# A change to a kernel

A Trainium2 kernel in raw Bass. Each change is traced through the code before it is run; then its result is given, and at the end why.

## The inputs

From the reference program:

~~~python
D_MODEL = 1024
BATCH = 1
SEQ = 512
DEPTH = 1
HEAD_DIM = 64
N_HEADS_NSA = 8
N_KV_NSA = 2
GROUP_NSA = N_HEADS_NSA // N_KV_NSA
N_HEADS_DIL = 8
ROPE_THETA = 500000.0
ROPE_DIM = HEAD_DIM // 4
CMP_BLOCK = 32
CMP_STRIDE = 16
CMP_HIDDEN = 256
SLC_BLOCK = 64
SLC_TOPK = 16
WIN_NSA = 512
DIL_CONFIGS = ((128, 1), (512, 4), (2048, 16))
BAND_BLOCK = 128
SLC_CHUNK = 64
N_EXPERTS = 32
TOP_K = 4
D_FF = D_MODEL
SWIGLU_LIMIT = 7.0
SWIGLU_ALPHA = 1.702
RMS_EPS = 1e-6
NEG_INF = -1e30
FORCE_SCORE = 1e9
Q_NSA = N_HEADS_NSA * HEAD_DIM
KV_NSA = N_KV_NSA * HEAD_DIM
Q_DIL = N_HEADS_DIL * HEAD_DIM
MIX_WIDTH = Q_NSA + Q_DIL
IN_WIDTHS = (Q_NSA, KV_NSA, KV_NSA, KV_NSA, KV_NSA, KV_NSA, KV_NSA, 3 * N_HEADS_NSA, Q_DIL, Q_DIL, Q_DIL)
IN_WIDTH = sum(IN_WIDTHS)
IN_SPLITS = tuple(int(s) for s in np.cumsum(IN_WIDTHS)[:-1])
SCALE = HEAD_DIM ** -0.5
kernel_name = "hybrid_nsa_dilated_moe_layer"
_drawn_inputs = setup_inputs
def setup_inputs(seed: int = 0) -> dict:
    key = jax.random.key(seed)
    ks = jax.random.split(key, 26)
    f32 = jnp.float32
    L = DEPTH
    def nrm(k, shape, scale):
        return jax.random.normal(k, shape, f32) * scale
    def gain(k, shape):
        return 1.0 + 0.05 * jax.random.normal(k, shape, f32)
    start = jax.random.randint(ks[2], (BATCH, 1), 0, 2048, jnp.int32)
    return {
        "x": nrm(ks[0], (BATCH, SEQ, D_MODEL), 1.0),
        "c": nrm(ks[1], (BATCH, D_MODEL), 1.0),
        "positions": start + jnp.arange(SEQ, dtype=jnp.int32)[None, :],
        "w_ada": nrm(ks[3], (L, D_MODEL, 6 * D_MODEL), D_MODEL ** -0.5),
        "b_ada": nrm(ks[4], (L, 6 * D_MODEL), 0.02),
        "g_pre_mix": gain(ks[5], (L, D_MODEL)),
        "g_post_mix": gain(ks[6], (L, D_MODEL)),
        "g_pre_ffn": gain(ks[7], (L, D_MODEL)),
        "g_post_ffn": gain(ks[8], (L, D_MODEL)),
        "w_in": nrm(ks[9], (L, D_MODEL, IN_WIDTH), D_MODEL ** -0.5),
        "cmp_pos": nrm(ks[10], (L, CMP_BLOCK, HEAD_DIM), 0.1),
        "w_cmp_k1": nrm(ks[11], (L, CMP_BLOCK * HEAD_DIM, CMP_HIDDEN), (CMP_BLOCK * HEAD_DIM) ** -0.5),
        "w_cmp_k2": nrm(ks[12], (L, CMP_HIDDEN, HEAD_DIM), CMP_HIDDEN ** -0.5),
        "w_cmp_v1": nrm(ks[13], (L, CMP_BLOCK * HEAD_DIM, CMP_HIDDEN), (CMP_BLOCK * HEAD_DIM) ** -0.5),
        "w_cmp_v2": nrm(ks[14], (L, CMP_HIDDEN, HEAD_DIM), CMP_HIDDEN ** -0.5),
        "g_out_nsa": gain(ks[15], (L, Q_NSA)),
        "g_out_dil": gain(ks[16], (L, Q_DIL)),
        "w_o": nrm(ks[17], (L, MIX_WIDTH, D_MODEL), MIX_WIDTH ** -0.5),
        "w_router": nrm(ks[18], (L, D_MODEL, N_EXPERTS), D_MODEL ** -0.5),
        "b_router": nrm(ks[19], (L, N_EXPERTS), 0.01),
        "w_up": nrm(ks[20], (L, N_EXPERTS, D_MODEL, 2 * D_FF), D_MODEL ** -0.5),
        "b_up": nrm(ks[21], (L, N_EXPERTS, 2 * D_FF), 0.02),
        "w_down": nrm(ks[22], (L, N_EXPERTS, D_FF, D_MODEL), D_FF ** -0.5),
        "b_down": nrm(ks[23], (L, N_EXPERTS, D_MODEL), 0.02),
    }
def setup_inputs(seed=0):
    import zlib
    import numpy as np
    out = dict(_drawn_inputs(seed))
    spreads = {}
    factors = {'b_up': 6.024, 'b_down': 8.0}
    for name, (base, spread) in spreads.items():
        noise = np.random.default_rng([zlib.crc32(name.encode()), seed]).standard_normal(out[name].shape)
        drawn = base * np.exp(spread * noise) if base else spread * noise
        out[name] = __import__('jax').numpy.asarray(drawn.astype(out[name].dtype))
    for name, factor in factors.items():
        out[name] = (out[name] * factor).astype(out[name].dtype)
    return out
~~~

## The kernel

This version passes the check below. Parts that the changes do not touch are left out, as marked.

~~~python
from contextlib import ExitStack
import numpy as np
import concourse.bass as bass
from concourse import mybir
ALU = mybir.AluOpType
ACT = mybir.ActivationFunctionType
AX = mybir.AxisListType
F32 = mybir.dt.float32
BF16 = mybir.dt.bfloat16
I32 = mybir.dt.int32
U32 = mybir.dt.uint32
P = 128
SEQ = 512
D = 1024
NT = SEQ // P
KT = D // P
HD = 64
N_EXP = 32
# ... lines 19 to 22 left out
SLOTS = 32
TILE = 4096
LIMIT = 7.0
ALPHA = 1.702
N_SLC, N_WIN, N_DIL = 0, 1, 2
MAGIC = 12582912.0
MAX_CH = 104
N_CYC = 10
N_PART = 4 * N_CYC + 2
C_ID, C_QUART, C_SEL4, C_KEEP = 0, 128, 129, 130
C_TRI, C_LOGM, C_CM, C_CV, C_US, C_INVF = 130, 258, 770, 898, 1026, 1154
C_PCOL, C_TOK, C_KEYC, C_THIRD, C_ORD, C_SPLIT, C_KEYR, C_I96, C_LESS, C_RANK, C_FOLD, C_ALL = 1163, 1164, 1165, 1166, 1167, 1168, 1169, 1201, 1306, 1308, 1340, 1372
# ... lines 35 to 50 left out
def shape_constants():
# ... lines 52 to 58 left out
        mult = (dist >= 0) * ((dist <= 128).astype(int) + (dist % 4 == 0) + (dist % 16 == 0))
# ... lines 60 to 71 left out
    first = np.where(np.arange(N_EXP) < 1, 65536.0, np.where(np.arange(N_EXP) < 2, 32768.0, 0.0))
    t[:, C_KEYR:C_KEYR + N_EXP] = (first - np.arange(N_EXP))[None]
    t[0:N_EXP, C_KEYC] = first - np.arange(N_EXP)
    t[:, C_I96:C_I96 + MAX_CH + 1] = np.arange(MAX_CH + 1)[None]
# ... lines 76 to 83 left out
def hybrid_layer(nc, a, out):
# ... lines 85 to 89 left out
    w_up = a["w_up"][0].rearrange("e (p z j) n -> z p e (j n)", p=P, z=4)
    w_up2 = a["w_up"][0].rearrange("e (p z j) n -> z p e (j n)", p=P, z=2)
# ... lines 92 to 94 left out
    xn2_d = nc.dram_tensor("xn2_rows", (4 * SEQ, D // 4), F32).ap()
    x2_d = nc.dram_tensor("x2_rows", (SEQ, D), F32).ap()
    acc_d = nc.dram_tensor("token_sums", (SEQ, D), F32).ap()
    bias_d = nc.dram_tensor("bias_parts", (N_EXP, 36, D // 4), BF16).ap()
    halves = acc_d.rearrange("s (h n) -> (s h) n", h=2)
    gbf_d = nc.dram_tensor("gain_row", (P, D), F32).ap()
    mod_d = nc.dram_tensor("mod_rows", (2, D), F32).ap()
    with ExitStack() as ctx:
        W_ALL = 53200
        arena = ctx.enter_context(nc.sbuf_tensor("arena", [P, W_ALL], F32))
# ... lines 105 to 107 left out
        def take(at, *shape, parts=P, dt=F32):
            n = int(np.prod(shape))
            v = arena[0:parts, at:at + (n if dt in (F32, I32, U32) else n // 2)]
            if dt != F32:
                v = v.bitcast(dt)
            if len(shape) > 1:
                names = "abcd"[:len(shape)]
                v = v.rearrange(f"p ({' '.join(names)}) -> p {' '.join(names)}",
                                **{k: s for k, s in zip(names[1:], shape[1:])})
            return v
        def bc(ap, axis, n):
            v = ap.unsqueeze(axis)
            shape = list(v.shape)
            shape[axis] = n
            return v.broadcast_to(shape)
        tiles = [[take((6 * (1 - par) + n) * TILE, *((2, 2 * D) if n < 4 else (4, D))) for n in range(6)]
                 for par in range(2)]
        PRE_AT, KEEP_AT = 10 * TILE, 12 * TILE
        stage = [take(0, NT, 512), take(2048, NT, 512)]
        xn = take(0, NT, D)
# ... lines 128 to 135 left out
        xs = take(36864, NT, D)
# ... lines 137 to 145 left out
        bias_f = take(4096, 3 * D // 4)
        bias_b = take(26624, 3, 3 * D // 4, dt=BF16)
        gbf = take(6144, D)
        cur = [KEEP_AT]
        def put(*shape, parts=P, dt=F32):
            n = int(np.prod(shape))
# ... lines 152 to 158 left out
        ctab = put(3 * N_PART + 1, parts=1, dt=I32)
        fin = put(20)
        c_act = fin[:, 0:KT]
        biasw = put(4, D // 4, dt=BF16)
        gidx_all, gk = put(MAX_CH, dt=I32), put(NT, TOP_K)
# ... lines 164 to 170 left out
        in_chunk = take(cur[0], 16, MAX_CH, dt=BF16)
        row_all = take(cur[0] + 8 * MAX_CH, MAX_CH, parts=SLOTS, dt=I32)
        gate_bits = take(cur[0] + 9 * MAX_CH, 24).bitcast(BF16).rearrange("p (m n) -> p m n", n=16)
        ybuf = put(D)[SLOTS:2 * SLOTS, :]
        gate_all = put(MAX_CH)
# ... lines 176 to 200 left out
        ROUTE_AT = PRE_AT + TILE
# ... lines 202 to 205 left out
        def const(at, n):
            return cf[:, at - C_KEEP:at - C_KEEP + n]
# ... lines 208 to 211 left out
        R_AT = cur[0]
        pbuf = put(4, 512)
        ptb = put(3, 512)
        yrow = [take(CF_AT, D), take(V_AT, D)]
        ygain = take(MOE_AT + 256, D)
# ... lines 217 to 240 left out
        prod = take(R_AT + 1280, 16, 32)
        flatk, chunk_of, slot_of = [take(R_AT + 1792 + 16 * n, 16) for n in range(3)]
        gsum, fold_of = take(R_AT + 1848, NT), take(R_AT + 2112, 16)
        in_slot_tok = xgT_words.bitcast(BF16).rearrange("p (n s) -> p n s", s=SLOTS)
        gate_left = take(R_AT + 2096, 16)
        picked = xg_in[0:32, 0:NT * MAX_CH // 2].bitcast(BF16).rearrange("p (i c) -> p i c", c=MAX_CH)
        FIN_AT = 0 * TILE
        acc_in, gained_y = take(FIN_AT, NT, D), take(FIN_AT + TILE, NT, D)
        result, squared = take(FIN_AT + 2 * TILE, NT, D), take(FIN_AT + 3 * TILE, D)
        x2fin, gbf_fin = take(FIN_AT + 4 * TILE, NT, D), take(FIN_AT + 5 * TILE, D)
        last_slots, last_y = take(FIN_AT + 3 * TILE + D, SEQ), take(FIN_AT + 3 * TILE + D + SEQ, D // 4)
        token_row = take(FIN_AT + 3 * TILE + 2 * D, SEQ, parts=SLOTS)
        last_row = take(FIN_AT + 3 * TILE + 3 * D, 1, parts=SLOTS)
# ... lines 254 to 294 left out
        bconst, repl_ready, bias_split, bias_out = [sem(n) for n in ("bconst", "repl_ready", "bias_split", "bias_out")]
# ... lines 296 to 299 left out
        xn_ready, tile_tr, ev_dve, ev_act = [sem(n) for n in ("xn_ready", "tile_tr", "ev_dve", "ev_act")]
        pj_ps, pj_ev, roped, tg_ps, tg_ev, ab_ready = [
            sem(n) for n in ("pj_ps", "pj_ev", "roped", "tg_ps", "tg_ev", "ab_ready")]
        blk_ready, hid_u, gel_in, gel_out, hid_ready, hid_tr, hid_sb, cv_ps, cv_sb = [
            sem(n) for n in ("blk_ready", "hid_u", "gel_in", "gel_out", "hid_ready", "hid_tr",
                             "hid_sb", "cv_ps", "cv_sb")]
        sc_ps, sc_in, sc_exp, pc_ready, pc_tr, pc_sb = [
            sem(n) for n in ("sc_ps", "sc_in", "sc_exp", "pc_ready", "pc_tr", "pc_sb")]
        qk_done, neg_ready, exp_done, scl_ready, scaled_act, scaled_pool = [
            sem(n) for n in ("qk_done", "neg_ready", "exp_done", "scl_ready", "scaled_act", "scaled_pool")]
        tr_done, pt_dve, pv_done, o_ev, o_sq = [
            sem(n) for n in ("tr_done", "pt_dve", "pv_done", "o_ev", "o_sq")]
        sq_added, osum_ps, orstd_ready, y_nsa, y_sum, yg_ready = [
            sem(n) for n in ("sq_added", "osum_ps", "orstd_ready", "y_nsa", "y_sum", "yg_ready")]
        diag_ready, diag_ps, wo_ps, x2_ready, x2_out, xn2_out, logit_ps, mask_ready, count_ps, ctab_ready = [
            sem(n) for n in ("diag_ready", "diag_ps", "wo_ps", "x2_ready", "x2_out", "xn2_out", "logit_ps",
                             "mask_ready", "count_ps", "ctab_ready")]
        gx_in, gx_out = sem("gx_in"), sem("gx_out")
        tile_in = [[sem(f"tile_in{par}{n}") for n in range(6)] for par in range(2)]
        tile_used = [sem(f"tile_used{n}") for n in range(6)]
# ... lines 320 to 326 stand in the diff
            sem(n) for n in ("pick_ready", "pick_ps", "idx_ready", "gathered", "xg_turned", "xgT_ready")]
        glu_ready, sig_ready, act_ready, y_ready, turn = [
            sem(n) for n in ("glu_ready", "sig_ready", "act_ready", "y_ready", "pool_turn")]
        actT_ready = [sem("actT_ready0"), sem("actT_ready1")]
        written, gate_ready, gate_ps, gate_sb, row_idx_moved, rows_zero, filled = [
# ... lines 332 to 338 stand in the diff
        fin_dve, gain_ready, row_sums, last_out, y_tail = [
            sem(n) for n in ("fin_dve", "gain_ready", "row_sums", "last_out", "y_tail")]
        x2_in = [sem(f"x2_in{i}") for i in range(NT)]
        PJ = {n: NT * n for n in range(6)}
        def pj_bank(t):
            return 4 + t if t < NT else t % 2
        GROUPS = [("qraw", j) for j in range(4)] + [("qrot", j) for j in range(4)] + \
                 [("dup", j) for j in range(6)] + [("kwin", j) for j in range(2)] + \
                 [("qdil", j) for j in range(4)] + [("kdil", j) for j in range(4)]
        at_group = {g: n for n, g in enumerate(GROUPS)}
        NORM_X, NORM_O = range(2)
        SQ_X, SQ_ALL = 4, 4 + 3 * NT
        def y_norm(i):
            return 3 + 2 * i, SQ_X + 3 * i + 2
        def h_norm(i):
            return 4 + 2 * i, SQ_X + 3 * i + 3
        NORM_ALL = 2 + 2 * NT
        ORD, NCH, FIRST = 0, N_PART, 2 * N_PART
        UP_ORDER = [(0, 0), (1, 0), (0, 1), (1, 1), (0, 2), (0, 3), (1, 2), (1, 3)]
        TILE_H, TILE_2 = 0, 8
# ... lines 359 to 364 left out
        def _(sp):
# ... lines 366 to 380 left out
            def load_rows():
                by_place = a["b_ada"][:, 3 * D:5 * D].rearrange("l (z p j) -> p (l z) j", z=2, p=P)
# ... lines 383 to 419 left out
                if (kind, m) == ("ada", 10):
                    sp.wait_ge(tg_ps, at_group[("dup", 5)] + 1)
                    sp.dma_start(wv_half[1], w_c1[1][:, 8:16, :]).then_inc(wv_in, 16)
            def load_tile(n, par, e):
                part = w_up[n] if n < 4 else w_dn[n - 4]
                src = part[:, bass.ds(e, 1)] if not isinstance(e, int) else part[:, e:e + 1]
                sp.dma_start(take((6 * (1 - par) + n) * TILE, TILE), src.rearrange("p e n -> p (e n)"))\
                  .then_inc(tile_in[par][n], 16)
            def load_bias(b4, e):
                src = bias_d[bass.ds(e, 1)] if not isinstance(e, int) else bias_d[e:e + 1]
                sp.dma_start(biasw[0:36, b4, :], src.rearrange("e r n -> (e r) n")).then_inc(biasw_in[b4], 16)
            sp.wait_ge(bconst, BCONST)
            fill = halves.rearrange("(r p) n -> p r n", p=P)
            for half in range(2):
                sp.dma_start(fill[:, 4 * half:4 * half + 4], bc(zero, 1, 4)).then_inc(filled, 16)
            sp.wait_ge(osum_ps, 1)
            load_tile(0, 1, 1)
# ... lines 437 to 442 stand in the diff
                    sp.dma_start(x2_d[i * P:(i + 1) * P, :], xs[:, i, :]).then_inc(x2_out, 16)
                sp.wait_ge(xn_ready, NT + i + 1)
                if i:
                    sp.wait_ge(xn2_out, 16 * i)
                sp.dma_start(xn2_d[4 * i * P:4 * (i + 1) * P, :].rearrange("(p h) n -> p (h n)", h=4), yrow[i % 2])\
                  .then_inc(xn2_out, 16)
                if i == NT - 1:
                    sp.wait_ge(x2_ready, NT)
                    sp.dma_start(x2_d[i * P:(i + 1) * P, :], xs[:, i, :]).then_inc(x2_out, 16)
# ... lines 452 to 457 stand in the diff
                    slot_used(at_ring[("wo", 1)])
                    load_tile(3, 1, 1)
            def of_place(table, q, lo, hi):
                return sp.value_load(ctab[0:1, bass.ds(q + table, 1)] if not isinstance(q, int)
                                     else ctab[0:1, q + table:q + table + 1], min_val=lo, max_val=hi)
            sp.wait_ge(bias_out, 96)
            sp.wait_ge(bconst, BCONST)
            load_bias(2, 1)
            load_bias(0, 0)
            sp.wait_ge(logit_ps, NT + 1)
# ... lines 468 to 480 stand in the diff
                used = of_place(FIRST, done, 1, MAX_CH)
                if par:
                    load_bias(slot, e)
                for n in (0, 1):
                    sp.wait_ge(tile_used[n], used)
                    load_tile(n, par, e)
                sp.wait_ge(tile_used[2], used)
                sp.wait_ge(tile_used[3], used)
                sp.dma_start(take((6 * (1 - par) + 2) * TILE, 2 * TILE), w_up2[1][:, bass.ds(e, 1)].rearrange("p e n -> p (e n)"))\
                  .then_inc(tile_in[par][3], 16)
                for n in (4, 5):
                    sp.wait_ge(tile_used[n], used)
                    if not par and n == 4:
                        load_bias(slot, e)
                    load_tile(n, par, e)
            with sp.Fori(0, N_CYC) as cyc:
                load_expert(cyc * 4 + 2, cyc * 4 + 1, 1, 1)
# ... lines 498 to 500 left out
            total = of_place(FIRST, N_PART, N_PART, MAX_CH - 3)
            sp.wait_ge(tile_used[5], of_place(FIRST, N_PART - 1, N_PART - 1, MAX_CH - 4))
            sp.dma_start(token_row, tokens).then_inc(filled, 16)
            sp.dma_start(gbf_fin, gbf_d).then_inc(x2_back, 16)
            sp.wait_ge(written, (total - 1) * 16 + FILLED)
# ... lines 506 to 514 left out
        def _(pool):
# ... lines 516 to 524 left out
            for part in range(3):
# ... lines 526 to 528 left out
                if part < 2:
                    pool.tensor_tensor(bias_f, bias_f, split, ALU.subtract).then_inc(bias_split, 1)
# ... lines 531 to 542 left out
            for dst, at, n in ((trib, C_TRI, P), (usb, C_US, P), (cm_b, C_CM, P),
                               (expb[:, 0:1], C_PCOL, 1)):
                pool.tensor_copy(dst, const(at, n)).then_inc(bconst, 1)
            pool.tensor_copy(ordb[:, 0:32], const(C_ORD, 1).broadcast_to([P, 32])).then_inc(bconst, 1)
            pool.tensor_copy(ordb[:, 32:33], const(C_SPLIT, 1)).then_inc(bconst, 1)
            pool.tensor_scalar(tokb[:, :, 0], const(C_TOK, 1).broadcast_to([P, NT]), -1.0, None, ALU.mult)\
# ... lines 549 to 551 left out
            pool.tensor_scalar(bsel.rearrange("p y g s -> p (y g) s"), bc(const(C_I96, 12), 2, SLOTS),
                               const(C_THIRD, 1), None, ALU.is_equal).then_inc(bconst, 1)
# ... lines 554 to 573 left out
            for i in range(NT):
                pool.tensor_scalar(repl[0:32, i].rearrange("p (g s) -> p g s", g=4), bc(ident[0:32, 0:32], 1, 4),
                                   4.0 * P * (NT - i) if i else 1.0, None, ALU.mult).then_inc(repl_ready, 1)
            pool.memset(xg_in, 0.0).then_inc(rows_zero, 1)
            pool.tensor_copy(idxs, const(C_PCOL, 1)[0:SLOTS]).then_inc(row_idx_moved, 1)
            pool.wait_ge(rows_zero, 1)
            pool.wait_ge(row_idx_moved, 1)
            def scatter(sums, rows):
                pool.indirect_dma_start(sums, bass.IndirectOffsetOnAxis(idxs, 0), rows, None,
                                        bounds_check=SEQ - 1, oob_is_err=False, compute_op=ALU.add).then_inc(written, 16)
            pool.wait_ge(filled, 32)
            scatter(halves, zero[0:SLOTS, :])
            pool.wait_ge(xn2_out, 16 * NT)
            def gather(rows):
                pool.indirect_dma_start(xg_in, None, xn2_d, bass.IndirectOffsetOnAxis(rows, 0),
                                         bounds_check=4 * SEQ - 1, oob_is_err=False).then_inc(gathered, 16)
            pool.wait_ge(written, FILLED)
            pool.wait_ge(idx_ready, 1)
            gather(idxf)
            pool.wait_ge(order_sb, GATES)
            gates = gk.rearrange("p i k -> p (i k)")
            pool.tensor_copy(gate_bits[:, 0], gates).then_inc(repl_ready, 1)
            pool.wait_ge(repl_ready, NT + 1)
            pool.tensor_tensor(gate_left, gates, gate_bits[:, 0], ALU.subtract).then_inc(repl_ready, 1)
            pool.wait_ge(repl_ready, NT + 2)
# ... lines 599 to 614 stand in the diff
                pool.wait_ge(xg_turned, c)
                gather(gidx_all[:, c:c + 1])
            pool.wait_ge(ctab_ready, 1)
            total = pool.value_load(ctab[0:1, FIRST + N_PART:FIRST + N_PART + 1], min_val=N_PART, max_val=MAX_CH - 3)
            def add_rows(c):
                pool.wait_ge(written, c * 16 + FILLED)
                pool.sem_inc(turn, 1)
                pool.tensor_copy(idxs, row_all[:, bass.ds(c, 1)]).then_inc(row_idx_moved, 1)
                pool.wait_ge(row_idx_moved, c + 2)
                pool.sem_inc(turn, 1)
                pool.wait_ge(y_ready, c + 2)
                pool.sem_inc(turn, 1)
                scatter(acc_d, ybuf)
            pool.wait_ge(idx_ready, 3)
            with pool.Fori(0, total - 1) as c:
                pool.wait_ge(gathered, c * 16 + 48)
                pool.sem_inc(turn, 1)
# ... lines 632 to 642 left out
        def _(act_e):
# ... lines 644 to 649 left out
            def square(src, col, before):
                act_e.activation(junk, src, ACT.Square, accum_out=st[:, 0, col:col + 1]).then_inc(sumsq, 1)
                act_e.wait_ge(sumsq, before + 1)
            act_e.wait_ge(c_in, 16)
            act_e.activation(ctmp[:, 0, :], cvec, ACT.Exp, scale=-1.0).then_inc(silu_e, 1)
            act_e.wait_ge(silu_ready, 1)
            act_e.wait_ge(x_in, 16 * NT)
            for i in range(NT):
                act_e.activation(xn[:, i, :], xs[:, i, :], ACT.Square, accum_out=st[:, 0, i:i + 1])\
                    .then_inc(sumsq, 1)
            root(NORM_X)
            for half in range(2):
                act_e.wait_ge(ab_ready, half + 1)
                for kt in (4 * half + 1, 4 * half + 3):
                    act_e.wait_ge(tile_tr, TILE_H + kt + 1)
                    act_e.activation(hT[:, kt, :], ps[:, TURN_BANK[kt], :], ACT.Identity, bias=ab1[:, 8 + kt:9 + kt],
                                     scale=ab1[:, kt:kt + 1]).then_inc(ev_act, 1)
            def proj_evac(n):
                for i in range(NT):
# ... lines 669 to 688 left out
                    elif n == 2:
# ... lines 690 to 694 left out
                        act_e.activation(sg[:, i, :], b[:, 256:280], ACT.Exp, scale=-1.0).then_inc(pj_ev, 1)
# ... lines 696 to 703 left out
            def gelu(i):
                if i == 2:
# ... lines 706 to 708 left out
                    act_e.activation(gel_e, gel_t, ACT.Exp, scale=-2.0 * float(np.sqrt(2.0 / np.pi)))\
                        .then_inc(gel_out, 1)
            def exps(u):
# ... lines 712 to 715 left out
                for i, at in rows:
                    for h in range(2):
                        n, pb = stat(u, i) + h, probs[:, u % 4, h, span(i, at)]
                        scores, sign = (pb, -1.0) if ty == N_DIL else (ps[:, (u + 1) % 2 * 2 + h, span(i, at)], 1.0)
                        ins = act_e.activation(pb, scores, ACT.Exp, scale=sign, bias=negm[:, n:n + 1],
                                               accum_out=lsum[:, n:n + 1])
                ins.then_inc(exp_done, 1)
            def scale_first(u):
                act_e.wait_ge(scl_ready, u + 1)
                for n, (i, at) in enumerate(units[u][2]):
                    pb = probs[:, u % 4, 0, span(i, at)]
                    ins = act_e.activation(pb, pb, ACT.Copy, scale=scl[:, u % 4, 2 * n:2 * n + 1])
                ins.then_inc(scaled_act, 1)
            def pair_squares(pr):
# ... lines 730 to 732 left out
                act_e.activation(osq[:, pr, :], ps[:, 6 + pr % 2, :], ACT.Square).then_inc(o_sq, 1)
# ... lines 734 to 767 left out
            for i in range(NT):
                for n in range(2):
                    t = 2 * i + n
                    half = yrow[i % 2][:, 512 * n:512 * (n + 1)]
                    act_e.wait_ge(wo_ps, 2 * t + 1)
                    if i >= 2 and n == 0:
                        act_e.wait_ge(xn2_out, 16 * (i - 1))
                    act_e.activation(half, ps[:, t % 2 * 2, :], ACT.Copy, scale=orstd[:, i:i + 1]).then_inc(y_nsa, 1)
                    act_e.wait_ge(y_sum, t + 1)
                    square(half, 4 * n + i, SQ_X + 3 * i + n)
                root_of(y_norm(i)[0], i)
                act_e.wait_ge(x2_ready, i + 1)
                act_e.activation(yrow[i % 2], xs[:, i, :], ACT.Square, accum_out=st[:, 5, i:i + 1]).then_inc(sumsq, 1)
                act_e.wait_ge(tile_tr, TILE_2 + 2 * i + 2)
                act_e.activation(hT[:, 4:8, i * P:(i + 1) * P], ps[:, 5, :].rearrange("p (k q) -> p k q", q=P), ACT.Copy)\
                    .then_inc(ev_act, 1)
                root_of(h_norm(i)[0], 4 + i)
            act_e.wait_ge(gx_in, 1)
            act_e.activation(gk, gk, ACT.Exp).then_inc(gx_out, 1)
# ... lines 787 to 792 stand in the diff
                .then_inc(picked_sb, 1)
            act_e.wait_ge(spread_ps, 1)
            act_e.activation(gidx_all, ps[:, 2, 0:MAX_CH], ACT.Identity, scale=-1.0, bias=ck[:, C_QUART:C_QUART + 1])\
                .then_inc(idx_ready, 1)
            act_e.wait_ge(gate_ps, 1)
            for g in range(4):
                ins = act_e.activation(gate_all[SLOTS * g:SLOTS * (g + 1)], ps[0:32, 6, 0:MAX_CH], ACT.Copy)
            ins.then_inc(gate_sb, 1)
            act_e.wait_ge(gate_sb, 1)
            def sigmoids(c):
                for y in range(2):
                    act_e.wait_ge(glu_ready, c * 2 + y + 1)
                    act_e.activation(sw_s[:, y], sw_g[:, y], ACT.Sigmoid, scale=ALPHA).then_inc(sig_ready, 1)
            sigmoids(0)
            with act_e.Fori(0, total - 1) as c:
                act_e.wait_ge(tile_used[5], c + 1)
                act_e.wait_ge(written, c * 16 + FILLED)
                act_e.sem_inc(act_turn, 1)
                for g in range(4):
                    rows = slice(SLOTS * g, SLOTS * (g + 1))
                    ins = act_e.activation(ybuf[:, 256 * g:256 * (g + 1)], ps[rows, 5, 0:256], ACT.Copy,
                                           scale=gate_all[rows, bass.ds(c, 1)])
# ... lines 815 to 817 left out
            for i in range(NT):
                act_e.wait_ge(row_sums, i + 1)
                act_e.activation(squared, acc_in[:, i, :], ACT.Square, accum_out=fin[:, i:i + 1]).then_inc(sumsq, 1)
                act_e.wait_ge(sumsq, SQ_ALL + i + 1)
            act_e.wait_ge(ms_ready, NORM_ALL + 1)
            act_e.activation(fin[:, 8:12], fin[:, 0:4], ACT.Sqrt, scale=1.0 / D, bias=fin[:, 19:20])
            act_e.activation(fin[:, 4:8], fin[:, 0:4], ACT.Identity, scale=1.0 / D, bias=fin[:, 19:20])\
                .then_inc(root_ready, 1)
        @block.vector
        def _(v):
            links = [0]
            def link(ins):
                links[0] += 1
                ins.then_inc(chain, 1)
                v.wait_ge(chain, links[0])
# ... lines 833 to 842 left out
            def rstd_of(place, sums, col):
                k, squares = place
# ... lines 845 to 848 left out
                v.tensor_scalar(ms, sums[0], 1.0 / D, EPS, ALU.mult, ALU.add).then_inc(ms_ready, 1)
# ... lines 850 to 861 left out
            v.tensor_copy(silu_c, bc(c_act, 2, 32)).then_inc(silu_ready, 1)
# ... lines 863 to 886 left out
            rstd(NORM_X, 4, D)
            for i in range(NT):
                v.tensor_scalar(xn[:, i, :], xs[:, i, :], st[:, 3, i:i + 1], None, ALU.mult).then_inc(xn_ready, 1)
            for half in range(2):
                lo = 4 * half
# ... lines 892 to 894 left out
                for at in (lo, 8 + lo):
# ... lines 896 to 898 left out
                link(v.scalar_tensor_tensor(out=ab1[:, lo:lo + 4], in0=modc[:, 8 + lo:12 + lo], scalar=1.0,
                                            in1=vt[:, 48 + lo:52 + lo], op0=ALU.add, op1=ALU.mult))
                v.tensor_copy(ab1[:, 8 + lo:12 + lo], modc[:, lo:lo + 4]).then_inc(ab_ready, 1)
                v.wait_ge(ab_ready, half + 1)
                for kt in (lo, lo + 2):
                    v.wait_ge(tile_tr, TILE_H + kt + 1)
# ... lines 905 to 909 left out
            link(v.tensor_tensor(ang, bc(posf, 2, 8), bc(const(C_INVF, 8), 1, NT), ALU.mult))
            C1, C2 = 6.28125, 0.00193500518798828125
            C3 = 2.0 * np.pi - C1 - C2
            for w, quarter in ((0, 0.0), (1, 0.25)):
                k = rk[:, w]
                link(v.tensor_scalar(k, ang, 1.0 / (2.0 * np.pi), quarter, ALU.mult, ALU.add))
                link(v.tensor_scalar(k, k, MAGIC, MAGIC, ALU.add, ALU.subtract))
# ... lines 917 to 926 left out
            def rope(view, n, heads_n):
                x1, x2 = view[:, :, :, 0:8], view[:, :, :, 8:16]
                cos, sin = bc(trig[:, 1], 2, heads_n), bc(trig[:, 0], 2, heads_n)
# ... lines 930 to 934 left out
                v.tensor_tensor(x1, tb[0], tb[1], ALU.subtract)
# ... lines 936 to 988 left out
            for q in range(4):
                src = bass.AP(kc.tensor, kc.offset + q * SEQ, [[kc.ap[0][0], P], [2, 16], [16, 31]])
                ins = v.tensor_tensor(blk[:, :, q, 0:31], src, bc(posT, 2, 31), ALU.add)
# ... lines 992 to 1023 left out
            for g in range(2):
                src = bc(hps[:, :, 64 + 32 * g:96 + 32 * g], 2, 4)
# ... lines 1026 to 1045 left out
            v.tensor_tensor(p_view, s_view, bc(m32, 2, 32), ALU.add).then_inc(sc_in, 1)
            gain_diag(0, 0, 2)
            def row_max(u):
# ... lines 1049 to 1052 left out
                for i, at in units[u][2]:
                    n = stat(u, i)
                    if units[u][0] == N_DIL:
                        for h in range(2):
                            ins = v.tensor_tensor_reduce(probs[:, u % 4, h, span(i, at)], ps[:, b + h, span(i, at)],
                                                         const(C_LOGM + (3 - i) * P, (i + 1) * P), -1.0, 3.0e38,
# ... lines 1059 to 1062 left out
            def sums(u):
                ty, pr, rows = units[u]
                v.wait_ge(exp_done, u + 1)
                first, width_s = stat(u, rows[0][0]), 2 * len(rows)
                ls = lsum[:, first:first + width_s]
# ... lines 1068 to 1089 left out
            def compressed_probs():
# ... lines 1091 to 1094 left out
                link(v.tensor_tensor(p_view, p_view, bc(g32, 2, 32), ALU.mult))
                valid = const(C_CV, P).rearrange("p (i c) -> p i c", c=32)
                p4 = p_cmp.rearrange("p i (h c) -> p i h c", c=32)
                v.tensor_tensor(p4, p4, bc(valid, 2, 8), ALU.mult).then_inc(pc_ready, 1)
# ... lines 1099 to 1129 left out
            v.tensor_tensor(wr, wr, bc(ab2[:, 0:8], 2, 32), ALU.mult).then_inc(order_sb, 1)
# ... lines 1131 to 1135 left out
            def route(i):
# ... lines 1137 to 1141 left out
                ins = v.tensor_tensor(gk[:, i, :], top8[:, i, 0:TOP_K], top8[:, i, 0:1].broadcast_to([P, TOP_K]),
                                      ALU.subtract)
# ... lines 1144 to 1147 left out
                link(v.tensor_tensor(mine, bc(const(C_I96, 32), 1, TOP_K), bc(eidx[:, i, :], 2, 32), ALU.is_equal))
# ... lines 1149 to 1152 left out
            for i in range(NT):
# ... lines 1154 to 1169 left out
                v.wait_ge(tile_tr, TILE_2 + 2 * i + 1)
# ... lines 1171 to 1180 left out
            v.scalar_tensor_tensor(out=first_slot, in0=bc(const(C_RANK, SLOTS), 1, NT), scalar=float(2 * SEQ),
                                   in1=bc(first_at, 2, SLOTS), op0=ALU.add, op1=ALU.is_equal).then_inc(order_sb, 1)
            each = ps[0:32, 6, 32:33]
            v.scalar_tensor_tensor(out=key_r, in0=ps[0:32, 6, 0:32], scalar=32.0, in1=const(C_KEYR, 32)[0:32],
                                   op0=ALU.mult, op1=ALU.add)
            link(v.scalar_tensor_tensor(out=key_c, in0=each, scalar=32.0, in1=const(C_KEYC, 1)[0:32],
                                        op0=ALU.mult, op1=ALU.add))
            v.tensor_scalar(above, key_r, key_c, None, ALU.is_lt).then_inc(order_sb, 1)
            link(v.tensor_scalar(n_c, each, 1.0 / SLOTS, (SLOTS - 1.0) / SLOTS - 0.5 + 0.5 / SLOTS,
                                 ALU.mult, ALU.add))
            link(v.tensor_scalar(n_c, n_c, MAGIC, None, ALU.add))
            v.wait_ge(order_ps, RANK)
            v.tensor_scalar(at_rank, ps[0:32, 7, 0:32], const(C_PCOL, 1)[0:32], None, ALU.is_equal)\
                .then_inc(order_sb, 1)
            v.wait_ge(order_ps, FIRST_OUT)
            v.tensor_scalar(idxf, ps[:, 1, 0:1], ck[:, C_QUART:C_QUART + 1], ps[:, 1, 1:2], ALU.add, ALU.add)\
                .then_inc(idx_ready, 1)
            link(v.tensor_scalar(n_c, n_c, MAGIC, 1.0, ALU.subtract, ALU.max))
            link(v.tensor_scalar(less, n_c, const(C_LESS, 1)[0:32], const(C_LESS + 1, 1)[0:32], ALU.mult, ALU.add))
            link(v.tensor_scalar(less, less, MAGIC, MAGIC, ALU.add, ALU.subtract))
# ... lines 1201 to 1208 left out
            v.tensor_scalar(later2, starts, at, 2.0, ALU.subtract, ALU.is_gt)
            v.tensor_scalar(next1, starts, at, -1.0, ALU.subtract, ALU.is_equal).then_inc(order_sb, 1)
            for n in range(2):
                v.tensor_scalar(at_pos[n], const(C_I96, N_PART)[0:32], at, 2.0 * n, ALU.subtract, ALU.is_equal)
                ins = v.tensor_scalar(before_pos[n][:, 0:N_PART + 1], const(C_I96, N_PART + 1)[0:32], at, 2.0 * n,
                                      ALU.subtract, ALU.is_gt)
            ins.then_inc(order_sb, 1)
            v.wait_ge(gx_out, 1)
            link(v.tensor_reduce(gsum, gk, AX.X, ALU.add))
            link(v.reciprocal(gsum, gsum))
            v.tensor_tensor(gk, gk, bc(gsum, 2, TOP_K), ALU.mult).then_inc(order_sb, 1)
            v.wait_ge(order_ps, OFF)
            link(v.tensor_scalar(turned_words[:, 0:96], ps[:, 7, 96:192], float(SLOTS), None, ALU.mult))
            v.wait_ge(order_ps, LISTS)
            v.tensor_copy(ctab, ps[0:1, 4, 0:3 * N_PART + 1]).then_inc(ctab_ready, 1)
            v.tensor_tensor(flat_e, in_expert, bc(off, 1, NT), ALU.add)
            link(v.tensor_tensor(over, in_expert, bc(first_n, 1, NT), ALU.is_ge))
            link(v.tensor_tensor(over, over, bc(jump, 1, NT), ALU.mult))
            link(v.tensor_tensor(flat_e, flat_e, over, ALU.add))
            link(v.tensor_tensor(prod.rearrange("p (i k) e -> p i k e", k=TOP_K), oh4, bc(flat_e, 2, TOP_K), ALU.mult))
# ... lines 1229 to 1240 stand in the diff
                v.tensor_tensor(in_slot_gate[m], in_slot, bc(gate_bits[:, m], 2, SLOTS), ALU.mult).then_inc(gate_ready, 1)
            def turn_rows(step):
                rows = xg_in.rearrange("p (r j) -> p j r", j=KT)
                v.transpose(turned, rows).then_inc(xg_turned, 1)
            def spread(step):
                step(v.tensor_tensor(turned, turned, bc(ab2[:, 0:8], 2, SLOTS), ALU.mult))
            def shift_rows():
                v.tensor_tensor(xgT, turned, bc(ab2[:, 8:16], 2, SLOTS), ALU.add).then_inc(xgT_ready, 1)
            v.wait_ge(gathered, 16)
            turn_rows(link)
            v.wait_ge(xg_turned, 1)
            spread(link)
            gate_slots(0)
            v.wait_ge(pick_ps, 1)
            shift_rows()
            v.wait_ge(y_ready, 1)
            gate_slots(1)
            v.wait_ge(spread_ps, 1)
            gate_slots(2)
            v.wait_ge(idx_ready, 2)
            v.tensor_scalar(row_all, ps[0:SLOTS, 2, 0:MAX_CH], -0.25, float(SEQ), ALU.mult, ALU.add).then_inc(idx_ready, 1)
            v.wait_ge(gate_ps, 1)
            v.wait_ge(ctab_ready, 1)
            total = v.value_load(ctab[0:1, FIRST + N_PART:FIRST + N_PART + 1], min_val=1, max_val=MAX_CH - 3)
# ... lines 1265 to 1304 left out
            for g in range(4):
                v.tensor_scalar(last_slots[SLOTS * g:SLOTS * (g + 1)], token_row, last_row, None, ALU.is_equal)
# ... lines 1307 to 1332 left out
        def _(pe):
# ... lines 1334 to 1368 left out
            def turn_tiles(part):
                for kt in part:
# ... lines 1371 to 1376 left out
                    ins.then_inc(tile_tr, 1)
# ... lines 1378 to 1440 left out
            def turn_groups(lo, hi):
                for g in range(lo, hi):
# ... lines 1443 to 1495 left out
            def compressed_scores():
# ... lines 1497 to 1499 left out
                for i in range(NT):
                    rhs = bc(cm_b[:, 32 * i:32 * (i + 1)], 1, 8)
# ... lines 1502 to 1563 left out
            def pv(u):
# ... lines 1565 to 1576 left out
                for i, at in rows:
                    for kb in range(i + 1):
                        for h in range(2):
# ... lines 1580 to 1582 left out
                            first = kb == 0 and (ty == N_DIL or ty == N_SLC and i == 0)
                            ins = pe.matmul(ps[64 * h:64 * h + 64, bank, i * P:(i + 1) * P], val,
                                            pT[:, u % 2, h, span(0, at + kb)], start=first,
# ... lines 1586 to 1611 left out
            def turn_x2(i):
# ... lines 1613 to 1616 left out
                else:
                    pe.wait_ge(order_sb, SCALED)
                for half in range(2):
                    for k in range(4):
                        ins = pe.transpose(ps[:, 4 + half, k * P:(k + 1) * P], xs[:, i, 4 * half + k:D:KT], ident)
                    ins.then_inc(tile_tr, 1)
# ... lines 1623 to 1668 left out
            pe.wait_ge(order_sb, FIRST_IN)
# ... lines 1670 to 1674 left out
            pe.wait_ge(order_sb, ABOVE)
            pe.matmul(ps[0:32, 7, 0:32], onesb[0:32, 0:32], above, start=True, stop=True).then_inc(order_ps, 1)
            keep_warm(1)
            pe.wait_ge(order_sb, AT_RANK)
            pe.matmul(ps[0:32, 7, 64:66], at_rank, ordb[0:32, 31:33], start=True, stop=True)
            pe.matmul(ps[0:32, 7, 32:64], ordb[0:32, 0:32], at_rank, start=True, stop=True).then_inc(order_ps, 1)
            keep_warm(8)
            pe.wait_ge(order_sb, LATER)
            pe.matmul(ps[:, 7, 96:128], n_b[0], later, start=True, stop=False)
            pe.matmul(ps[:, 7, 96:128], n_b[1], later2, start=False, stop=True)
            pe.matmul(ps[:, 7, 128:160], n_b[0], next1, start=True, stop=True)
            pe.matmul(ps[:, 7, 160:192], n_b[0], identb[0:32, 0:32], start=True, stop=True).then_inc(order_ps, 1)
            pe.wait_ge(order_sb, TABLES)
            pe.matmul(ps[0:1, 4, ORD:ORD + N_PART], expb[0:32, 0:1], at_pos[0], start=True, stop=True)
            for n in range(2):
                pe.matmul(ps[0:1, 4, NCH:NCH + N_PART], n_b[n][:, 0:1], at_pos[n], start=(n == 0), stop=(n == 1))
            for n in range(2):
                ins = pe.matmul(ps[0:1, 4, FIRST:FIRST + N_PART + 1], n_b[n][:, 0:1], before_pos[n][:, 0:N_PART + 1],
# ... lines 1693 to 1699 stand in the diff
                    pe.matmul(ps[0:32, 3, MAX_CH * i:MAX_CH * (i + 1)], in_slot[:, n, :], in_chunk[:, n, :],
                              start=(k == 0), stop=(k == TOP_K - 1))
            for n in range(16):
                ins = pe.matmul(ps[0:32, 3, 0:MAX_CH], in_slot_tok[:, n, :], in_chunk[:, n, :], start=(n == 0), stop=(n == 15))
            ins.then_inc(pick_ps, 1)
            def gate_products(m):
                pe.wait_ge(gate_ready, m + 1)
                for n in range(16):
                    ins = pe.matmul(ps[0:32, 6, 0:MAX_CH], in_slot_gate[m][:, n, :], in_chunk[:, n, :],
                                    start=(m == 0 and n == 0), stop=(m == 2 and n == 15))
                return ins
            gate_products(0)
            pe.wait_ge(picked_sb, 1)
            pe.wait_ge(repl_ready, NT)
            for i in range(NT):
# ... lines 1715 to 1731 stand in the diff
                        return ps[SLOTS * g:SLOTS * (g + 1), bank, 0:256]
# ... lines 1733 to 1739 stand in the diff
                                ins = pe.matmul(out_of(y, g), xgT[:, 2 * n + k, :],
                                                tiles[par][n][:, k, at:at + 256],
                                                start=(n == 0 and k == 0), stop=False)
                        if y:
                            ins.then_inc(tile_used[n], 1)
                        if n == 3:
                            pe.wait_ge(biasw_in[slot], bias_loads)
                            for g in range(4):
                                ins = pe.matmul(out_of(y, g), bsel[:, y, g, :], biasw[:, slot, :],
                                                start=False, stop=True)
                            ins.then_inc(up_ps[y], 1)
                    pe.wait_ge(y_ready, c + 1)
                    for g in range(4):
                        pe.matmul(out_of(5, g), bsel[:, 2, g, :], biasw[:, slot, :], start=True, stop=False)
                    for y in range(2):
                        pe.wait_ge(actT_ready[y], c + 1)
                        pe.wait_ge(tile_in[par][4 + y], loads)
                        for k in range(4):
                            for g in range(4):
                                ins = pe.matmul(out_of(5, g), actT[:, y, k, :],
                                                tiles[par][4 + y][:, k, 256 * g:256 * (g + 1)],
# ... lines 1761 to 1771 left out
            pe.wait_ge(idx_ready, 3)
# ... lines 1773 to 1780 left out
_INS = ["x", "c", "positions", "w_ada", "b_ada", "g_pre_mix", "g_post_mix", "g_pre_ffn", "g_post_ffn", "w_in",
        "cmp_pos", "w_cmp_k1", "w_cmp_k2", "w_cmp_v1", "w_cmp_v2", "g_out_nsa", "g_out_dil", "w_o", "w_router",
        "b_router", "w_up", "b_up", "w_down", "b_down"]
def kernel(**inputs):
# ... lines 1785 to 1792 left out
    out = nc.dram_tensor("out_y", (SEQ, D), F32, kind="ExternalOutput").ap()
    hybrid_layer(nc, args, out)
    r = _run(nc, [arrays], core_ids=[0])
    return np.asarray(r.results[0]["out_y"]).reshape(1, SEQ, D)
~~~

## The check

Each version is built for the chip and then run in the instruction-level simulator with its race detector on. The run must end, and the outputs must be finite and agree with the reference within bounds. A version can fail by a data race, a semaphore race, a deadlock, NaN or inf, wrong values, a read of memory that it has not written, or a refusal by the build. The simulator fills memory that was never written with NaN and refuses most reads of bytes that still belong to an earlier tile.

## Change 1, to the kernel above

~~~diff
--- before.py
+++ after.py
@@ -320,7 +320,7 @@
         gbf_out, x2_back, idx_moved, act_turn, picked_sb, spread_ps = [
             sem(n) for n in ("gbf_out", "x2_back", "idx_moved", "act_turn", "picked_sb", "spread_ps")]
         order_sb, order_ps = [sem(n) for n in ("order_sb", "order_ps")]
-        SCALED, FIRST_IN, ABOVE, AT_RANK, LATER, TABLES, GATES, PLACES = 1, 2, 3, 4, 5, 6, 7, 8
+        SCALED, FIRST_IN, ABOVE, AT_RANK, LATER, TABLES, GATES, PLACES, CHUNKS = 1, 2, 3, 4, 5, 6, 7, 8, 9
         FIRST_OUT, RANK, POS, OFF, LISTS = 1, 2, 3, 4, 5
         biasw_in = [sem(f"biasw_in{n}") for n in range(4)]
         pick_ready, pick_ps, idx_ready, gathered, xg_turned, xgT_ready = [
@@ -332,7 +332,8 @@
             sem(n) for n in ("written", "gate_ready", "gate_ps", "gate_sb", "row_idx_moved", "rows_zero", "filled")]
         FILLED = 16
         POOL_GAINS = 2
-        BIT_STEPS, SLOT_STEPS = 4, 9
+        BIT_STEPS = 4
+        BY_ACT = 4
         up_ps = [sem("up_ps0"), sem("up_ps1")]
         fin_in = [sem(f"fin_in{i}") for i in range(NT)]
         out_done, tail_chain = sem("out_done"), sem("tail_chain")
@@ -437,6 +438,9 @@
             load_tile(1, 1, 1)
             load_tile(4, 1, 1)
             load_tile(5, 1, 1)
+            def load_rows_of(lo, hi):
+                sp.dma_start(take((6 + 3) * TILE + lo * D, (hi - lo) * D), w_up[3][:, 0, lo * D:hi * D])\
+                  .then_inc(tile_in[0][3], 16)
             for i in range(NT):
                 if i < NT - 1:
                     sp.wait_ge(x2_ready, i + 1)
@@ -452,6 +456,10 @@
                 if i == 0:
                     load_tile(0, 0, 0)
                     load_tile(1, 0, 0)
+                if i in (1, 2):
+                    sp.wait_ge(tile_tr, TILE_2 + 2 * (i + 1))
+                    sp.wait_ge(x2_out, 16 * (i + 1))
+                    load_rows_of(i - 1 if i == 1 else i, i + 1)
                 if i == NT - 2:
                     slot_used(at_ring[("wo", 0)])
                     load_tile(2, 1, 1)
@@ -468,13 +476,13 @@
             load_tile(2, 0, 0)
             sp.wait_ge(tile_tr, TILE_2 + 2 * NT)
             sp.wait_ge(x2_out, 16 * NT)
-            load_tile(3, 0, 0)
+            load_rows_of(NT - 1, NT)
             sp.wait_ge(xn2_out, 16 * NT)
             sp.wait_ge(mask_ready, NT)
             load_tile(4, 0, 0)
             sp.wait_ge(ctab_ready, 1)
             sp.wait_ge(idx_ready, 1)
-            sp.wait_ge(pick_ready, 1)
+            sp.wait_ge(pick_ready, 2)
             load_tile(5, 0, 0)
             def load_expert(q, done, par, slot):
                 e = of_place(ORD, q, 0, N_EXP - 1)
@@ -599,16 +607,6 @@
             pool.tensor_copy(gate_bits[:, 1], gate_left).then_inc(repl_ready, 1)
             pool.wait_ge(repl_ready, NT + 3)
             pool.tensor_tensor(gate_bits[:, 2], gate_left, gate_bits[:, 1], ALU.subtract).then_inc(repl_ready, 1)
-            pool.wait_ge(order_sb, PLACES)
-            pool.tensor_scalar(slot_of, flatk, (0.5 + 2.0 ** -14) / SLOTS, MAGIC, ALU.mult, ALU.add).then_inc(repl_ready, 1)
-            pool.wait_ge(repl_ready, NT + BIT_STEPS + 1)
-            pool.tensor_scalar(slot_of, slot_of, MAGIC, 2.0 * SLOTS, ALU.subtract, ALU.mult).then_inc(repl_ready, 1)
-            pool.wait_ge(repl_ready, NT + BIT_STEPS + 2)
-            pool.tensor_tensor(slot_of, flatk, slot_of, ALU.subtract).then_inc(repl_ready, 1)
-            pool.wait_ge(repl_ready, NT + BIT_STEPS + 3)
-            pool.tensor_scalar(slot_of, slot_of, 0.5, None, ALU.add).then_inc(repl_ready, 1)
-            pool.wait_ge(repl_ready, NT + BIT_STEPS + 4)
-            pool.tensor_tensor(fold_of, slot_of, slot_of, ALU.mult).then_inc(repl_ready, 1)
             pool.wait_ge(idx_ready, 2)
             for c in (1, 2):
                 pool.wait_ge(gathered, 16 * c)
@@ -787,6 +785,15 @@
             act_e.activation(actT[:, 0, 0, 0:16], ab2, ACT.Sigmoid).then_inc(y_ready, 1)
             act_e.wait_ge(ctab_ready, 1)
             total = act_e.value_load(ctab[0:1, FIRST + N_PART:FIRST + N_PART + 1], min_val=1, max_val=MAX_CH - 3)
+            act_e.wait_ge(order_sb, CHUNKS)
+            apart = prod.rearrange("p n e -> p (n e)")[:, 0:BY_ACT * MAX_CH].rearrange("p (n c) -> p n c", c=MAX_CH)
+            for n in range(BY_ACT):
+                ins = act_e.activation(apart[:, n, :], const(C_I96, MAX_CH), ACT.Square, scale=-1.0,
+                                       bias=chunk_of[:, 16 - BY_ACT + n:17 - BY_ACT + n])
+            ins.then_inc(gx_out, 1)
+            act_e.wait_ge(gx_out, 2)
+            act_e.activation(in_chunk[:, 16 - BY_ACT:16], apart, ACT.Relu, scale=-1.0, bias=const(C_I96 + 1, 1))\
+                .then_inc(pick_ready, 1)
             act_e.wait_ge(pick_ps, 1)
             act_e.wait_ge(xg_turned, 1)
             act_e.activation(picked, ps[0:32, 3, 0:NT * MAX_CH].rearrange("p (i c) -> p i c", c=MAX_CH), ACT.Copy)\
@@ -1229,12 +1236,16 @@
             v.tensor_reduce(flatk, prod, AX.X, ALU.add).then_inc(order_sb, 1)
             v.wait_ge(order_sb, PLACES)
             link(v.tensor_scalar(chunk_of, flatk, 1.0 / SLOTS, 0.5 / SLOTS - 0.5, ALU.mult, ALU.add))
-            link(v.tensor_scalar(chunk_of, chunk_of, MAGIC, MAGIC, ALU.add, ALU.subtract))
+            v.tensor_scalar(chunk_of, chunk_of, MAGIC, MAGIC, ALU.add, ALU.subtract).then_inc(order_sb, 1)
+            link(v.tensor_scalar(slot_of, flatk, (0.5 + 2.0 ** -14) / SLOTS, MAGIC, ALU.mult, ALU.add))
+            link(v.tensor_scalar(slot_of, slot_of, MAGIC, 2.0 * SLOTS, ALU.subtract, ALU.mult))
+            link(v.scalar_tensor_tensor(out=slot_of, in0=flatk, scalar=0.5, in1=slot_of, op0=ALU.add, op1=ALU.subtract))
+            link(v.tensor_tensor(fold_of, slot_of, slot_of, ALU.mult))
+            v.wait_ge(order_sb, CHUNKS)
             chunks = const(C_I96, MAX_CH)
             v.wait_ge(written, FILLED)
             v.tensor_tensor(in_chunk[:, 0:12], bc(chunks, 1, 12), bc(chunk_of[:, 0:12], 2, MAX_CH), ALU.is_equal)
-            v.tensor_tensor(in_chunk[:, 12:16], bc(chunks, 1, 4), bc(chunk_of[:, 12:16], 2, MAX_CH), ALU.is_equal)
-            v.wait_ge(repl_ready, NT + SLOT_STEPS)
+            v.wait_ge(repl_ready, NT + BIT_STEPS)
             link(v.tensor_tensor(in_slot, bc(const(C_FOLD, SLOTS), 1, 16), bc(fold_of, 2, SLOTS), ALU.is_equal))
             v.tensor_scalar(in_slot_tok, in_slot, const(C_TOK, 1), None, ALU.mult).then_inc(pick_ready, 1)
             def gate_slots(m):
@@ -1693,7 +1704,7 @@
                                 start=(n == 0), stop=(n == 1))
             ins.then_inc(order_ps, 1)
             keep_warm(24)
-            pe.wait_ge(pick_ready, 1)
+            pe.wait_ge(pick_ready, 2)
             for i in range(1, NT):
                 for k in range(TOP_K):
                     n = TOP_K * (i - 1) + k
@@ -1715,17 +1726,20 @@
                 ins = pe.matmul(ps[:, 2, 0:MAX_CH], repl[0:32, i, :], picked[:, i, :], start=(i == 0),
                                 stop=(i == NT - 1))
             ins.then_inc(spread_ps, 1)
+            pe.wait_ge(idx_ready, 1)
+            pe.wait_ge(ctab_ready, 1)
+            chunks_0 = pe.value_load(ctab[0:1, NCH:NCH + 1], min_val=1, max_val=16)
+            first_0 = pe.value_load(ctab[0:1, FIRST:FIRST + 1], min_val=0, max_val=MAX_CH)
             gate_products(1)
             ins = gate_products(2)
             ins.then_inc(gate_ps, 1)
-            pe.wait_ge(idx_ready, 1)
-            pe.wait_ge(ctab_ready, 1)
             def part(q, par, slot, loads, bias_loads, with_third):
                 def of_part(table, lo, hi):
                     at = ctab[0:1, q + table:q + table + 1] if isinstance(q, int) else ctab[0:1, bass.ds(q + table, 1)]
                     return pe.value_load(at, min_val=lo, max_val=hi)
-                chunks = of_part(NCH, 1, 16)
-                first = of_part(FIRST, 0, MAX_CH)
+                known = isinstance(q, int) and q == 0
+                chunks = chunks_0 if known else of_part(NCH, 1, 16)
+                first = first_0 if known else of_part(FIRST, 0, MAX_CH)
                 with pe.Fori(0, chunks) as j:
                     c = first + j
                     def out_of(bank, g):
@@ -1733,7 +1747,8 @@
                     pe.wait_ge(xgT_ready, c + 1)
                     for y, n in UP_ORDER:
                         if y == 0:
-                            pe.wait_ge(tile_in[par][3 if n == 2 and with_third else n], loads)
+                            place = 3 if n == 2 and with_third else n
+                            pe.wait_ge(tile_in[par][place], loads + (32 if (par, place) == (0, 3) else 0))
                         for k in range(2):
                             for g in range(4):
                                 at = y * D + 256 * g
~~~

### Trace

1. The hunks, in order.
 - Constants: `CHUNKS` = 9 on `order_sb`. `SLOT_STEPS` goes, `BIT_STEPS` stays 4, and `BY_ACT` = 4 is new.
 - SP: `load_rows_of` splits the load of tile (par 0, n 3) into three DMAs on `tile_in[0][3]`. Two are issued inside the row loop.
 - SP: `pick_ready` wait becomes 2 before `load_tile(5, 0, 0)`.
 - Pool: the five `slot_of`/`fold_of` steps and the `order_sb, PLACES` wait are removed.
 - ACT: columns 12..15 of `in_chunk` are built through `apart`, a view of `prod`. New increments go to `gx_out` and `pick_ready`.
 - Vector: `chunk_of` now increments `order_sb`. The slot arithmetic moves here, the 12:16 compare goes, and the `repl_ready` wait shrinks.
 - PE: `pick_ready` wait becomes 2. Two table loads are hoisted for part 0, and the `tile_in[0][3]` threshold gains 32.

2. Shapes of the split load. The destination is `(6 + 3) * TILE` = 36864, the same words as `xs`, with 1024 words per row. At i=1, `lo` = 0 and `hi` = 2, which is 2048 words. At i=2, it is 2..3, and after the loop 3..4. Together they cover 0..4 once each. A `w_up` quarter has j = 1024/(128·4) = 2 rows of 2048, so 4096 words per partition. `w_up[3][:, 0, lo*D:hi*D]` has shape [128, (hi-lo)·1024] and matches `take`.

3. Can a row of `xs` still be in use when overwritten? The readers shown for row i are the `x2_d` store, the ACT square, the PE transposes and the normalisation behind `xn_ready`. At i=1, SP has passed `xn_ready` ≥ NT+2, so rows 0 and 1 are normalised. That result needs the ACT squares through the row's root. `tile_tr` ≥ TILE_2+4 covers both halves of the transposes for rows 0 and 1. `x2_out` ≥ 32 is the full count of the two stores issued so far, so both have finished reading. At i=2 the values are NT+3, TILE_2+6 and 48, again full. At the end, TILE_2+8 and 64 guard row 3. All shown readers are covered, although the normalisation lines themselves are left out.

4. Can the new SP waits block? ACT waits `tile_tr` ≥ TILE_2+2i+2 before `root_of(h_norm(i)[0], 4 + i)`, and normalised row i depends on that root. SP has already waited for that row's `xn_ready`, so the `tile_tr` wait is already met. The `x2_out` waits concern only DMAs already issued: rows 0 and 1 at i=1, and rows 0..2 at i=2. ACT at i=3 needs `xn2_out` ≥ 32, whose two stores were issued before the i=2 waits. No cycle forms.

5. Count on `tile_in[0][3]`. The first use had 16 and now has 48, and PE waits `loads + 32` = 48. A second load brings 64 and the wait becomes 32+32. Both n=3 and n=2 with the third-tile route give `place` = 3, so both get the offset. n=2 without it uses `tile_in[0][2]`. par 1 gets none. The Trainium skill's DMA page warns that DMAs sharing a semaphore make partial counts meaningless; here the only printed wait is for the full sum of all three. The next load follows `tile_used[2]` and `tile_used[3]`, so it cannot fill the count early.

6. The ACT arithmetic. `Square` with scale -1 and bias `chunk_of[:, 12+n]` gives (chunk − c)² for c in 0..103. `Relu` with scale -1 and bias `const(C_I96 + 1, 1)` = 1.0 gives 1 at equality and 0 otherwise, exact in bf16. Bias slices for n=0..3 are columns 12..15. `apart` takes 4·104 = 416 words of the 512 in `prod`: R_AT+1280 to R_AT+1696, ending before `chunk_of` at R_AT+1792. All operands are SBUF and legal for ACT.

7. Ordering around `apart`. The last shown reader of `prod` is the reduce to `flatk`, increment 8 of `order_sb`. Vector waits for it, then `chunk_of` makes 9. ACT waits 9, so both are finished. The Relu reads all four squares after `gx_out` ≥ 2: the Exp gave 1 and the last square gives 2, and ACT is strict FIFO. Vector's earlier `gx_out` wait of 1 can only be met by the Exp. Whether `in_slot` or the gate products alias `prod` sits in omitted lines.

8. Ordering around `in_chunk[:, 12:16]`. Vector waits `written, FILLED` before writing columns 0:12, which suggests that the zero rows read by the fills and first scatter alias this area. ACT has no such wait, and `order_sb` 9 is raised before Vector performs its own. Is that a race? `in_chunk` starts at cur[0]; each column set is 52 words, so ACT writes words 624..832 and Vector 0..624. The zero source is 512 words wide, by the shape of `halves`. If it begins at cur[0] it ends at 512, below ACT's words. Its definition is left out, so no overlap with ACT's part is shown. This stays the open risk.

9. The constants read by ACT: `C_I96 - C_KEEP` = 1071, above the 1024 words `yrow[0]` overwrites at CF_AT. Vector reads the same constants in the same phase. `load_tile(5, 0, 0)` now waits for both makers through `pick_ready` 2.

10. Moved slot arithmetic. The old form was flatk − r, then +0.5, then squared. The new form is (flatk + 0.5) − r, then squared, with r the same rounded multiple of 64. These small half-integers are exact in fp32. Each step has `link`, and `chunk_of` is guarded by `order_sb, CHUNKS` before its first read on Vector.

11. Semaphore counts after the Pool removal. `repl_ready` gets NT from `repl`, then copy, subtract, copy, subtract: NT+4 = NT+`BIT_STEPS`. Vector's wait therefore covers all three `gate_bits`. Pool goes on to `idx_ready` 2, which follows `spread_ps` and thus the picks, so the dropped PLACES wait is implied.

12. `pick_ready` comes once from ACT and once from Vector. Printed waits ask for 2 only, so increment order does not matter. ACT needs `order_sb` 9 from Vector; Vector needs `gx_out` 1, given earlier by ACT, and Pool's counts, which need GATES = 7 only. There is no cycle.

13. PE hoist. `chunks_0` and `first_0` are read after `ctab_ready` from NCH and FIRST, exactly what part q=0 reads. `idx_ready` 1 comes from Vector's `idxf`, independent of the gate products. Other parts still load their own values.

14. Weighing. Counts, values and row reuse agree. The riskiest access is ACT's write of `in_chunk[:, 12:16]` without `written`. It closes only if the 512-word zero source lies below word 624; `.then_inc(pick_ready, 1)` with the waits of 2 closes its consumer side. The forecast is a pass, with a data race as the main alternative.

Verdict before the run: it passes the check (chance of passing: 77 in 100).

### Result

The version failed with a data race.

~~~text
RaceCondition: Single-core race (core 0)
WRITE(arena) without proper synchronization with prior op READ(arena) that updates written to 16, but this WRITE only waited on written >= 0. The prior op is SDMA packets on SWDGE queue 0 (qPoolDynamic) engines 0,1,2,3,4,5,6,7,8,9,10,11,12,13,14,15 (#8 on engine 0).
Prior Instruction I-588 :  PL DMACopy out=[dt.float32@token_sums_set:[[512, 1024], [1, 512]]] in=[dt.float32@arena_set+52544:[[53200, 32], [1, 512]], dt.int32@arena_set+50270:[[53200, 32], [1, 1]], R[Pool_val_511_586]] queue=qPoolDynamic mode=Copy oob_is_err=False cce_op=AluOpType.add single_packet=False ant_dge_precooked=False  update:S[written]+=16
Current Instruction I-1165 : ACT Activation wait:S[gx_out]>=2 out=[dt.bfloat16@arena_set+105376:[[106400, 128], [1, 416]]] in=[dt.float32@arena_set+46827:[[53200, 128], [1, 416]], dt.float32@arena_set+45095:[[53200, 128], [1, 1]], -1, 0] func=ActivationFunctionType.Relu  update:S[pick_ready]++1
~~~

## Trying a fix

Step 8 left this open. The message places the scatter's zero source at words 52544 to 53056; ACT's bf16 output offset 105376 is word 52688, running to 52896. ACT needs the `written, FILLED` wait that Vector already has before its own compare.

~~~diff
--- before.py
+++ after.py
@@ -792,4 +792,5 @@
                                        bias=chunk_of[:, 16 - BY_ACT + n:17 - BY_ACT + n])
             ins.then_inc(gx_out, 1)
+            act_e.wait_ge(written, FILLED)
             act_e.wait_ge(gx_out, 2)
             act_e.activation(in_chunk[:, 16 - BY_ACT:16], apart, ACT.Relu, scale=-1.0, bias=const(C_I96 + 1, 1))\
~~~

The wait for 16 holds the Relu until the scatter has finished reading the zeros, and the scatter itself follows both fills through `filled`. Later increments of `written` come after Pool's own wait for `FILLED`, so the count is safe. The first scatter needs nothing from this part of ACT, so no cycle forms. The remaining risk is an alias of `apart` in left-out lines, which this run had not yet reached. Chance of passing: 86 in 100.

The patched version passed the check.

The pass confirms that the added wait removes the reported race; the patched version was not run on a chip. It cures the fault and keeps every part of the change. It gives up only the overlap of the Relu with the first scatter. Moving Vector's `written` wait ahead of its increment to `CHUNKS` would also carry the order, but would hold ACT's squares too.

## Why change 1 failed

Of the values that a DMA's own semaphore takes, only the full completion count shows that the whole DMA has finished, its reading included; the rule comes from the Trainium skill's DMA page. Before the change, Vector wrote columns 12:16 behind `v.wait_ge(written, FILLED)`. Vector raises `order_sb` to `CHUNKS` before that wait, so the count that ACT took from it could not carry the order.

A chip is exposed too: a scatter still reading would add one-hot bit patterns into the token sums. How likely the two are to overlap in time was not measured.

The trace in hindsight. Step 8 found the exact pair and the missing wait and called it the open risk, but played it down with a guess: "If it begins at cur[0] it ends at 512, below ACT's words." The message shows otherwise. `in_chunk` begins at word 52064 (52688 minus 12·52), so the source begins 480 words in and ends at 992, covering ACT's 624 to 832.

The definition of `zero` is not printed, so its address could not be computed. The printed order was still strong evidence: Vector held both compares of `in_chunk` behind one wait, and the diff carried one of them to an engine that had no such wait at that point.

Step 14 repeated the condition, left it unmet and forecast a pass. Its "only if" was also too narrow: a source that began at word 832 or later, or a wait, would close the risk too. The `pick_ready` increment it named orders only the consumers of the columns, not the earlier DMA read beneath them. The patched version leaves the other counts as they were, among them 48 on `tile_in[0][3]`, and passes.

Step 6 also misplaced `chunk_of`: by the printed list `flatk` is at R_AT+1792 and `chunk_of` at R_AT+1808. `apart` ends at R_AT+1696, below both, so this slip played no part in the failure.

To carry over. When a write moves from one engine to another, list every wait that stood before it on the old engine. For each that guards bytes which the write or its operands use, find the same order on the new engine, for example through the same wait or through a semaphore raised after that wait. A wait on a DMA's completion that has no visible data use probably guards reused memory, and a guessed address does not discharge it.
